# A change to a kernel

A Trainium2 kernel in raw Bass. Each change is traced through the code before it is run; then its result is given, and at the end why.

## The inputs

From the reference program:

~~~python
D_MODEL = 1024
BATCH = 1
SEQ = 1024
DEPTH = 1
DEC_BATCH = 8
DEC_SEQ = 4
PAST_LEN = 8192
PAGE_SIZE = 128
SSM_D_INNER = 1536
SSM_HEAD_DIM = 64
SSM_HEADS = SSM_D_INNER // SSM_HEAD_DIM
SSM_GROUPS = 4
SSM_HEADS_PER_GROUP = SSM_HEADS // SSM_GROUPS
SSM_STATE = 128
SSM_CONV = 4
SSM_CHUNK = 128
SSM_CONV_DIM = SSM_D_INNER + 2 * SSM_GROUPS * SSM_STATE
GM_WIDTH = 512
GM_GROUPS = 4
GM_GROUP_DIM = GM_WIDTH // GM_GROUPS
GM_CHUNK = 128
IN_DIM = SSM_D_INNER + SSM_CONV_DIM + SSM_HEADS + 2 * GM_WIDTH
MEM_LEN = 256
MEM_HEADS = 4
MEM_HEAD_DIM = D_MODEL // MEM_HEADS
MOE_GROUPS = 4
MOE_EXPERTS_PER_GROUP = 4
MOE_EXPERTS = MOE_GROUPS * MOE_EXPERTS_PER_GROUP
MOE_TOP_K = 2
MOE_D_FF = 512
MOE_BLOCK = 128
NORM_EPS = 1e-6
kernel_name = 'hybrid_ssd_gmlp_hmoe_decode_step'
~~~

The reference program's inputs, by name, type and shape:

~~~text
x_prompt: float32 [1, 1024, 1024]
x_sample: float32 [8, 4, 1024]
mem_prompt: float32 [1, 256, 1024]
state_ssm: float32 [1, 8, 24, 64, 128]
state_conv: float32 [1, 8, 3, 2560]
cache_mem_k: float32 [1, 8, 256, 4, 256]
cache_mem_v: float32 [1, 8, 256, 4, 256]
norm_mix: float32 [1, 1024]
w_in: float32 [1, 1024, 5144]
conv_w: float32 [1, 4, 2560]
conv_b: float32 [1, 2560]
dt_bias: float32 [1, 24]
a_log: float32 [1, 24]
d_skip: float32 [1, 24]
ssm_norm: float32 [1, 1536]
w_a_proj: float32 [1, 1536, 1024]
gm_ln_g: float32 [1, 512]
gm_ln_b: float32 [1, 512]
gm_ws: float32 [1, 4, 128, 128]
gm_bs: float32 [1, 4, 128]
w_b_proj: float32 [1, 512, 1024]
w_gate: float32 [1, 1024, 2048]
b_gate: float32 [1, 2048]
w_out: float32 [1, 1024, 1024]
norm_mem: float32 [1, 1024]
norm_memkv: float32 [1, 1024]
w_mem_q: float32 [1, 1024, 1024]
w_mem_k: float32 [1, 1024, 1024]
w_mem_v: float32 [1, 1024, 1024]
w_mem_o: float32 [1, 1024, 1024]
norm_ffn: float32 [1, 1024]
w_router_group: float32 [1, 1024, 4]
b_router_group: float32 [1, 4]
w_router_expert: float32 [1, 1024, 16]
b_router_expert: float32 [1, 4, 4]
w_expert_gate: float32 [1, 16, 1024, 512]
w_expert_up: float32 [1, 16, 1024, 512]
w_expert_down: float32 [1, 16, 512, 1024]
norm_final: float32 [1024]
~~~

## The kernel

This version passes the check below. Parts that the changes do not touch are left out, as marked.

~~~python
from contextlib import ExitStack
import numpy as np
import concourse.bass as bass
import concourse.mybir as mybir
from concourse.alu_op_type import AluOpType as ALU
ACT = mybir.ActivationFunctionType
AX = mybir.AxisListType.X
F32 = mybir.dt.float32
I32 = mybir.dt.int32
U32 = mybir.dt.uint32
F32R = mybir.dt.float32r
P = 128
BANK = 512
D = 1024
SEQ = 1024
NB, LS = 8, 4
NS = NB * LS
T = SEQ + NS
NC = SEQ // P
NT = NC + 1
TP = NT * P
DK = D // P
H, HD, G, R, N = 24, 64, 4, 6, 128
DI = H * HD
# ... lines 25 to 35 left out
FF = 512
# ... lines 37 to 47 left out
    def __init__(self, eng, sem, base=0):
        self.eng, self.sem, self.base, self.n = eng, sem, base, 0
    def done(self, ins):
        self.n += 1
        ins.then_inc(self.sem, 1)
        self.eng.wait_ge(self.sem, self.base + self.n)
# ... lines 54 to 77 left out
    def sem(self, name):
        s = self.nc.alloc_semaphore(name)
        self.sems.append(s)
        return s
# ... lines 82 to 92 left out
    ps = g.psum
# ... lines 94 to 124 left out
    nc, ps = g.nc, g.psum
# ... lines 126 to 192 left out
def matmul3(nc, out, ah, al, w_h, w_l, start, stop):
    nc.tensor.matmul(out, ah, w_h, start=start, stop=False)
    nc.tensor.matmul(out, ah, w_l, start=False, stop=False)
    return nc.tensor.matmul(out, al, w_h, start=False, stop=stop)
# ... lines 197 to 203 left out
class RowsIn:
    RING = 3
    def __init__(self, g, ctx):
        self.g = g
        self.x, self.gain = g.x_ring, g.gain_row[:]
        self.w, w_at = g.sb_at("r_w", [P, 2, DK, BANK], ctx=ctx)
        self.turned = TurnedIn(g, w_at)
        self.s_x = [g.sem(f"r_x_loaded{i}") for i in range(self.RING)]
        self.s_gain = g.sem("r_gain_loaded")
        self.s_w0 = [g.sem(f"r_first_w_loaded{i}") for i in range(DK // 2)]
        self.w_in = g.d["w_in"][0].rearrange("(k p) n -> p k n", p=P)
# ... lines 215 to 220 stand in the diff
        g = self.g
        for i, (name, n) in enumerate((("conv_w", CONV * CF), ("conv_b", CF))):
# ... lines 223 to 229 left out
    def load_rows(self, sp):
        g = self.g
        for dst, name in ((g.dtb[:], "dt_bias"), (g.dskip[:], "d_skip"), (g.lng[:], "gm_ln_g"),
                          (g.lnb[:], "gm_ln_b"), (g.bs[:].rearrange("p g t -> p (g t)"), "gm_bs")):
            sp.dma_start(dst, g.flat[name].partition_broadcast(P)).then_inc(self.s_row, 16)
    def load_x(self, sp, t):
        d, q = self.g.d, t % self.RING
        src = d["x_prompt"][0][t * P:(t + 1) * P, :] if t < NC else d["x_sample"].rearrange("b t n -> (b t) n")
        sp.dma_start(self.x[0:src.shape[0], q, :], src).then_inc(self.s_x[q], 16)
    def load(self, sp):
        self.load_x(sp, 0)
        sp.dma_start(self.gain, self.g.flat["norm_mix"].partition_broadcast(P)).then_inc(self.s_gain, 16)
        for p in range(DK // 2):
            sp.dma_start(self.w[:, 0, 2 * p:2 * p + 2, :], self.w_in[:, 2 * p:2 * p + 2, COL_V:COL_V + BANK]
# ... lines 244 to 246 left out
def stage_rows(g, first):
    nc, ps = g.nc, g.psum
    hh, hl = g.hT_high, g.hT_low
    x, gr, w, w_in = first.x, first.gain, first.w, first.w_in
    RING = first.RING
    NZ = DI // BANK
    TA, TB = 6, 3
    with ExitStack() as ctx:
        wh = g.sb("r_w_high", [P, DK, BANK], F32R, ctx=ctx)
        wl = g.sb("r_w_low", [P, DK, BANK], F32R, ctx=ctx)
# ... lines 257 to 259 left out
        zs = g.sb("r_z", [P, 3, BANK], ctx=ctx)
        junk = zs[:, 0:2, :].rearrange("p b n -> p (b n)")
        dtT = g.sb("r_dtT", [H, TP], ctx=ctx)
        st = g.sb("r_stats", [P, NT, 6], ctx=ctx)
        mv = g.sb("r_mv", [P, NT, 2], ctx=ctx)
        rs = g.sb("r_rstd", [P, NT], ctx=ctx)
# ... lines 266 to 270 left out
        s_at, s_ahr, s_alr, s_ast = (g.sem("r_acs_" + n) for n in ("turned", "high", "low", "stored"))
        s_sq, s_ms, s_xr, s_xn, s_tr, s_xz = (g.sem("r_x_" + n) for n in (
            "squared", "mean", "rstd", "normed", "turned", "padded"))
        s_w = [g.sem(f"r_w_loaded{i}") for i in range(2)]
        s_wdt = g.sem("r_wdt_loaded")
        s_mm = g.sem("r_product")
        s_ev = g.sem("r_evacuated")
        s_zst = [g.sem(f"r_z_stored{i}") for i in range(3)]
# ... lines 279 to 283 left out
        s_v = g.sem("r_v_chain")
        s_vm = g.sem("r_v_stats")
        s_vo = g.sem("r_v_out")
        s_vr = g.sem("r_v_rstd")
        s_act = g.sem("r_act")
        s_hh, s_hl = g.sem("r_act_high"), g.sem("r_act_low")
# ... lines 290 to 296 stand in the diff
            return w[:, j % 2, 2 * p:2 * p + 2, :].rearrange("p k n -> p (k n)")
        def tile(t, c):
            return t[:, :, c * P:(c + 1) * P]
        def turned(c):
            b = TB if c % 2 else TA
            return ps[:, b:b + 2, :].rearrange("p b (k t) -> p (b k) t", t=P)
        first_col = [COL_V] + [j * BANK for j in range(NZ)]
        block = ctx.enter_context(nc.Block("rows"))
        @block.sync
        def _(sp):
# ... lines 307 to 309 left out
            sp.dma_start(w[:, 1], w_in[:, :, first_col[1]:first_col[1] + BANK]).then_inc(s_w[1], 16)
            for t in range(RING, NT):
                sp.wait_ge(s_tr, t - RING + 1)
                if t == NC:
                    sp.wait_ge(s_xz, 1)
                first.load_x(sp, t)
                if t == RING:
# ... lines 317 to 324 stand in the diff
            sp.dma_start(g.out["gv"], g.v[0:NS, NT - 1, :]).then_inc(g.s_out, g.stored())
            sp.wait_ge(s_ahr, 2)
            for i in range(2):
# ... lines 328 to 332 left out
        def _(pe):
            def turn(t):
                pe.wait_ge(s_xn, t + 1)
                if t >= 2:
                    pe.wait_ge(s_hl, t - 1)
                b = TB if t % 2 else TA
                for k in range(DK):
                    tr = nc.tensor.transpose(ps[:, b + k // 4, (k % 4) * P:(k % 4 + 1) * P],
                                             x[:, t % RING, k * P:(k + 1) * P], g.ident[:])
                tr.then_inc(s_tr, 1)
# ... lines 343 to 346 left out
            def turn_state():
                pe.wait_ge(s_ve, 1)
                for f in range(CF):
# ... lines 350 to 373 stand in the diff
                        turn_vectors()
                    if n == 2:
                        turn_state()
# ... lines 377 to 379 left out
                            tr = nc.tensor.transpose(ps[:, 6, t * H:(t + 1) * H], dtT[:, t * P:(t + 1) * P],
                                                     g.ident[0:H, 0:H])
                        tr.then_inc(s_dt, 1)
                if j == 0:
                    pe.wait_ge(s_dl, 1)
                    pe.wait_ge(s_ve, 2)
                    for n in range(3):
                        for k in range(DK):
                            xs_ = slice(n * SLAB, (n + 1) * SLAB)
                            mm = matmul3(nc, ps[0:H, 3 + n, 0:SLAB], wdth[:, k, :], wdtl[:, k, :],
                                         hh[:, k, xs_], hl[:, k, xs_], k == 0, k == DK - 1)
                    mm.then_inc(s_dtT, 1)
                if j == 1:
                    pe.wait_ge(s_dta, 4)
                    a = g.dta[:, 0:NC, :].rearrange("p c h -> p (c h)")
                    nc.tensor.matmul(ps[:, 4, 0:NC * H], g.tri[:], a, start=True, stop=True)
                    nc.tensor.matmul(ps[0:NS, 4, NC * H:NT * H], g.btri[:], g.dta[0:NS, NC, :], start=True, stop=True)
                    nc.tensor.matmul(ps[:, 5, 0:NC * H], g.ones[:], a, start=True, stop=True)
                    nc.tensor.matmul(ps[0:NS, 5, NC * H:NT * H], g.same[:], g.dta[0:NS, NC, :],
                                     start=True, stop=True).then_inc(s_cum, 1)
                if j == 2:
                    pe.wait_ge(s_dta, 5)
                    for t in range(NC):
# ... lines 403 to 406 left out
        def _(act):
# ... lines 408 to 414 left out
            def decays():
                act.wait_ge(s_dta, 5)
                nc.scalar.activation(g.eacs[:], g.acs[:], ACT.Exp)
# ... lines 418 to 423 stand in the diff
                nc.scalar.activation(ah[:, 0, :], src, ACT.Copy).then_inc(s_ahr, 1)
                act.wait_ge(s_alr, 1)
                nc.scalar.activation(ah[:, 1, :], ah[:, 0, :].bitcast(F32), ACT.Copy, scale=-1.0)
                nc.scalar.activation(al[:, 1, :], al[:, 0, :].bitcast(F32), ACT.Copy, scale=-1.0).then_inc(s_ahr, 1)
            def w_high(j):
                if j:
                    act.wait_ge(s_w[j % 2], 16 * ((j + 1) // 2))
                for p in range(PW):
# ... lines 432 to 438 stand in the diff
                nc.scalar.activation(piece(wh, p), raw(0, p), ACT.Copy).then_inc(s_wh, 1)
            def square(t):
# ... lines 441 to 444 left out
            def high(c):
                act.wait_ge(s_tr, c + 1)
                nc.scalar.activation(tile(hh, c), turned(c), ACT.Copy).then_inc(s_hh, 1)
# ... lines 448 to 460 left out
            for j in range(NZ + 1):
                for c in range(NT):
# ... lines 463 to 475 stand in the diff
                    else:
                        if c == NT - 5:
                            act.wait_ge(s_stt, 1)
                        nc.scalar.activation(g.v[:, c, :], ps[:, n % 3, :], ACT.Gelu).then_inc(s_ev, 1)
# ... lines 480 to 483 left out
                if j == 1:
                    decays()
# ... lines 486 to 496 stand in the diff
                dve.wait_ge(s_xr, t + 1)
                nc.vector.scalar_tensor_tensor(x[:, t % RING, :], x[:, t % RING, :], xs[:, t:t + 1], gr,
                                               ALU.mult, ALU.mult).then_inc(s_xn, 1)
            def low(c):
                dve.wait_ge(s_hh, c + 1)
                nc.vector.tensor_tensor(tile(hl, c), turned(c), tile(hh, c).bitcast(F32), ALU.subtract).then_inc(s_hl, 1)
            def w_low_piece(j, p):
                dve.wait_ge(s_wh, j * PW + p + 1)
                nc.vector.tensor_tensor(piece(wl, p), raw(j, p), piece(wh, p).bitcast(F32),
                                        ALU.subtract).then_inc(s_wl, 1)
            def w_low(j):
                for p in range(PW):
# ... lines 509 to 518 left out
            low(1)
            dve.wait_ge(s_dh, 1)
            nc.vector.tensor_tensor(wdtl[:], wdt[:], wdth[:].bitcast(F32), ALU.subtract).then_inc(s_dl, 1)
# ... lines 522 to 527 stand in the diff
                    nc.vector.tensor_copy(g.veca[:], ps[:, VB, 0:VEC_A])
                    nc.vector.tensor_copy(g.vecb[:], ps[:, VB, VEC_A:VEC_A + VEC_B])
                    gates = VEC_A + VEC["b_gate"]
# ... lines 531 to 552 left out
            for dst, b in ((g.acs, 4), (tot, 5)):
                nc.vector.tensor_copy(dst[:, 0:NC, :], ps[:, b, 0:NC * H].rearrange("p (c h) -> p c h", h=H))
                op = nc.vector.tensor_copy(dst[0:NS, NC, :], ps[0:NS, b, NC * H:NT * H])
            ch.done(op)
            ch.done(nc.vector.tensor_tensor(t2[:], tot[:], g.acs[:], ALU.subtract))
            dve.wait_ge(s_act, 4)
            ch.done(nc.vector.tensor_tensor(g.dte[:], g.dt[:], t1[:], ALU.mult))
            w_low(3)
            dve.wait_ge(s_ahr, 1)
# ... lines 562 to 578 stand in the diff
                pool.wait_ge(s_sq, t + 1)
                nc.gpsimd.tensor_scalar(xs[:, t:t + 1], xs[:, t:t + 1], 1.0 / D, EPS, ALU.mult, ALU.add).then_inc(s_ms, 1)
                pool.wait_ge(s_ms, t + 1)
                nc.gpsimd.tensor_tensor(xs[:, t:t + 1], xs[:, t:t + 1], g.mhalf[:, 0:1], ALU.pow).then_inc(s_xr, 1)
                if t == NC - 2:
                    pool.wait_ge(s_tr, NC - RING + 1)
                    nc.gpsimd.memset(x[:, NC % RING, :], 0.0).then_inc(s_xz, 1)
            pool.wait_ge(s_vm, NT)
            nc.gpsimd.tensor_scalar(rs[:], mv[:, :, 1], 1.0, EPS, ALU.mult, ALU.add).then_inc(s_vm, 1)
            pool.wait_ge(s_vm, NT + 1)
            nc.gpsimd.tensor_tensor(rs[:], rs[:], g.mhalf[:, 0:NT], ALU.pow).then_inc(s_vr, 1)
# ... lines 590 to 593 left out
def stage_turned(g, first):
    nc, ps = g.nc, g.psum
    hh, hl = g.hT_high, g.hT_low
    WT, GB = 6, 7
    with ExitStack() as ctx:
        w, s_w = first.w, first.s_w
        wh = g.sb("t_w_high", [P, 2, DK, P], F32R, ctx=ctx)
        wl = g.sb("t_w_low", [P, 2, DK, P], F32R, ctx=ctx)
# ... lines 602 to 607 left out
        s_gw, s_gws, s_gz, s_gt, s_gT, s_gm, s_gb, s_gu = (g.sem("g_" + n) for n in (
            "w_loaded", "ws_loaded", "zeroed", "w_turned", "w_ready", "product", "biased", "gated"))
        s_mm = g.sem("t_product")
        s_wh, s_wl = g.sem("t_w_high_ready"), g.sem("t_w_low_ready")
# ... lines 612 to 622 left out
        block = ctx.enter_context(nc.Block("turned"))
# ... lines 624 to 626 left out
        def _(sp):
            sp.dma_start(wr[:], g.d["gm_ws"][0].rearrange("g t s -> t g s")).then_inc(s_gw, 16)
            def pair(i):
                for q in range(2):
                    sp.wait_ge(s_wl, i * 2 + q + 1)
# ... lines 632 to 642 left out
            for j in range(GMF):
                sp.wait_ge(s_wl, CF + j + 1)
# ... lines 645 to 650 left out
        def _(pe):
            def tile(f):
                q = f % 2
                pe.wait_ge(s_wl, f + 3)
                pe.wait_ge(s_pf, f + 1)
                for n in range(3):
                    x = slice(n * SLAB, (n + 1) * SLAB)
                    for k in range(DK):
                        mm = matmul3(nc, ps[:, 3 * q + n, 0:SLAB], wh[:, q, k, :], wl[:, q, k, :],
                                     hh[:, k, x], hl[:, k, x], k == 0, k == DK - 1)
                mm.then_inc(s_mm, 1)
            def gating(c):
                if c:
                    pe.wait_ge(s_gb, c)
                for gg in range(G):
                    if c < NC:
# ... lines 667 to 686 left out
            for c in range(NC):
# ... lines 688 to 694 left out
            gating(NC)
# ... lines 696 to 703 left out
        def _(act):
            act.sem_inc(s_pf, 2)
            def high(f, n, q):
                act.wait_ge(s_w[q], n * 16)
                nc.scalar.activation(wh[:, q], w[:, q], ACT.Copy).then_inc(s_wh, 1)
# ... lines 709 to 711 left out
            with act.Fori(0, CF // 2) as i:
                for q in range(2):
                    act.wait_ge(s_mm, i * 2 + q + 1)
# ... lines 715 to 723 left out
                for q in range(2):
                    act.wait_ge(s_co, i * 2 + q + 3)
                    nc.scalar.activation(ca[:, q, 0:SEQ], ca[:, q, 0:SEQ], ACT.Silu)
                    nc.scalar.activation(g.xbs[:, i * 2 + q, :].rearrange("p (b j) -> p b j", j=LS),
                                         sample_view(ca[:, q, :], 0, LS), ACT.Silu).then_inc(s_so, 1)
# ... lines 729 to 731 left out
            for f in range(GMF):
                act.wait_ge(s_mm, CF + f + 1)
                for n in range(3):
                    a = nc.scalar.activation(g.uT[:, f, n * SLAB:(n + 1) * SLAB], ps[:, 3 * (f % 2) + n, 0:SLAB], ACT.Gelu)
# ... lines 736 to 741 left out
        def _(dve):
            nc.vector.memset(cb[:, :, 0:CONV - 1], 0.0).then_inc(s_z, 1)
            dve.sem_inc(s_co, 2)
            dve.sem_inc(s_wl, 2)
# ... lines 746 to 748 left out
            def low(f, q):
                dve.wait_ge(s_wh, f + 1)
                nc.vector.tensor_tensor(wl[:, q], w[:, q], wh[:, q].bitcast(F32), ALU.subtract).then_inc(s_wl, 1)
# ... lines 752 to 774 left out
            with dve.Fori(1, NC + 1) as i:
# ... lines 776 to 811 left out
def stage_ssd(g):
    nc, ps = g.nc, g.psum
    hh, hl = g.hT_high, g.hT_low
# ... lines 815 to 818 left out
    STEPS = NC * G
# ... lines 820 to 822 left out
    with ExitStack() as ctx:
# ... lines 824 to 840 left out
        rs = g.sb("s_rs", [P, G], ctx=ctx)
        w = g.sb("s_w", [P, 2, DK, P], ctx=ctx)
        wh = g.sb("s_w_high", [P, 2, DK, P], F32R, ctx=ctx)
        wl = g.sb("s_w_low", [P, 2, DK, P], F32R, ctx=ctx)
# ... lines 845 to 859 left out
        s_wh, s_wl = g.sem("s_w_high_ready"), g.sem("s_w_low_ready")
# ... lines 861 to 864 left out
        def before(c, gg, k, first, do):
            if gg >= k:
                do(c, gg - k)
            elif not first:
# ... lines 869 to 873 left out
        def chunks(eng, body):
            body(0, True, False)
            with eng.Fori(1, NC - 1) as c:
                body(c, False, False)
            body(NC - 1, False, True)
# ... lines 879 to 881 left out
        def _(sp):
# ... lines 883 to 886 left out
            def load_z(c, gg):
                sp.dma_start(zin[:, gg, :], g.z_scr[c][:, gg * XW:(gg + 1) * XW]).then_inc(s_zin[gg], 16)
# ... lines 889 to 900 left out
            def body(c, first, last_):
                for gg in range(G):
# ... lines 903 to 906 left out
                    elif not last_:
# ... lines 908 to 917 left out
                    if gg % 2 and not last_:
                        i = 2 * c + gg // 2
                        sp.wait_ge(s_wl, i + 1)
# ... lines 921 to 930 left out
            for gg in range(G):
                store_y(NC - 1, gg)
# ... lines 933 to 938 left out
        def _(pe):
# ... lines 940 to 959 left out
            def turn(c, gg):
                n, q = c * 4 + gg, gg % 2
                pe.wait_ge(s_yn, n + G + 1)
                pe.wait_ge(s_ye, n + 4)
                pe.wait_ge(s_xr, min(n + 5, STEPS) if isinstance(c, int) else n + 5)
                for j in range(3):
                    tr = nc.tensor.transpose(ps[:, TR, j * P:(j + 1) * P], yn[:, q, j * P:(j + 1) * P], g.ident[:])
                tr.then_inc(s_yt, 1)
# ... lines 968 to 979 left out
            def gate(c, s):
                q, n = s // 3, s % 3
                if n == 0:
                    pe.wait_ge(s_wl, c * 2 + q + 1)
                pe.wait_ge(s_ge, c * 6 + s + 1)
                x = slice(n * SLAB, (n + 1) * SLAB)
                for k in range(DK):
                    mm = matmul3(nc, ps[:, GB + s % 2, 0:SLAB], wh[:, q, k, :], wl[:, q, k, :],
# ... lines 988 to 1012 left out
        def _(act):
# ... lines 1014 to 1018 left out
            def high(i, q, n):
                act.wait_ge(s_w[q], n * 16)
                nc.scalar.activation(wh[:, q], w[:, q], ACT.Copy).then_inc(s_wh, 1)
            def rows(c, gg):
                n, q = c * 4 + gg, gg % 2
                act.wait_ge(s_tx, n + 1)
                act.wait_ge(s_st, n + 1)
                nc.scalar.copy(xrb[:, q, :], ps[:, TR, :]).then_inc(s_xr, 1)
# ... lines 1027 to 1037 left out
            def scale(c, gg):
# ... lines 1039 to 1042 left out
                nc.scalar.activation(yn[:, q, :], yz[:, gg, :], ACT.Copy, scale=rs[:, gg:gg + 1]).then_inc(s_yn, 1)
# ... lines 1044 to 1086 left out
            for q in range(2):
                act.wait_ge(s_gst[q], 16 * NC)
        @block.vector
        def _(dve):
# ... lines 1091 to 1093 left out
            def low(i, q):
                dve.wait_ge(s_wh, i + 1)
                nc.vector.tensor_tensor(wl[:, q], w[:, q], wh[:, q].bitcast(F32), ALU.subtract).then_inc(s_wl, 1)
# ... lines 1097 to 1141 left out
        def _(pool):
# ... lines 1143 to 1167 left out
            def rstd(c, gg):
# ... lines 1169 to 1172 left out
                nc.gpsimd.tensor_tensor(rs[:, gg:gg + 1], ss[:, gg:gg + 1], g.mhalf[:, 0:1], ALU.pow).then_inc(s_rs, 1)
# ... lines 1174 to 1182 left out
def stage_ssd_sample(g, merge):
    nc, ps, c = g.nc, g.psum, NC
# ... lines 1185 to 1190 left out
    TB, ST = (0, 2), 5
    E0, D0, M0, S0, K0 = 0, XF * NB, XF * NB + H, XF * NB + H + NB, XF * NB + H + NB + R
    with ExitStack() as ctx:
# ... lines 1194 to 1234 left out
        def _(sp):
# ... lines 1236 to 1239 left out
            for gg in range(G):
                sp.dma_start(zin[gg * NS:(gg + 1) * NS, :], g.z_scr[c][0:NS, gg * XW:(gg + 1) * XW]).then_inc(s_z, 16)
# ... lines 1242 to 1265 left out
        def _(pe):
            own = g.ident[0:NS, 0:NS]
            for gg in range(G):
                rows = slice(gg * NS, (gg + 1) * NS)
# ... lines 1270 to 1297 left out
            def turn(u):
                pe.wait_ge(s_h0[u % RING], 16 * (u // RING + 1))
                if u < 2:
                    pe.wait_ge(s_xd, 1)
                    pe.wait_ge(s_xt, 1)
                    pe.wait_ge(s_bs, 1)
                else:
                    pe.wait_ge(s_hc, u - 1)
                for b in range(NB):
                    tr = nc.tensor.transpose(ps[:, TB[u % 2] + b // 4, (b % 4) * P:(b % 4 + 1) * P], h0[:, u % RING, b, :],
                                             g.ident[:])
                tr.then_inc(s_ht, 1)
# ... lines 1310 to 1440 left out
class MergeIn:
    KT = XF + GMF
# ... lines 1443 to 1452 left out
def stage_merge(g, first, query_w):
    nc, ps, d = g.nc, g.psum, g.d
    yh, yl = g.y_parts
    uh, ul = g.u_parts
    KT, KS = first.KT, first.KS
    with ExitStack() as ctx:
        g.sb("m_w_place", [P, KT, P], ctx=ctx)
        w = first.w
        wh = g.sb("m_w_high", [P, KT, P], F32R, ctx=ctx)
        wl = g.sb("m_w_low", [P, KT, P], F32R, ctx=ctx)
# ... lines 1463 to 1468 left out
        s_wh, s_wl = g.sem("m_w_high_ready"), g.sem("m_w_low_ready")
        s_mm = g.sem("m_product")
# ... lines 1471 to 1477 left out
        def _(sp):
            def weights(f, q):
                sp.wait_ge(s_wl, f * 2 + q + 1)
# ... lines 1481 to 1503 left out
        def _(pe):
            def product(m, q, acts):
                ah, al = ((uh, ul), (yh, yl))[q]
                pe.wait_ge(s_wl, m + 3)
                pe.wait_ge(s_pr, m + 1)
                kt = XF if q else GMF
                for n in range(3):
                    x = slice(n * SLAB, (n + 1) * SLAB)
                    for k in range(kt):
                        if n == 0:
                            acts(k)
                        j = (0 if q else XF) + k
                        mm = matmul3(nc, ps[:, 3 * q + n, 0:SLAB], wh[:, j, :], wl[:, j, :], ah[:, k, x], al[:, k, x],
                                     k == 0, k == kt - 1)
                mm.then_inc(s_mm, 1)
            product(0, 0, lambda k: pe.wait_ge(s_sl, k + 1))
            product(1, 1, lambda k: pe.wait_ge(s_sl, GMF + k + 1))
# ... lines 1521 to 1524 left out
        def _(act):
            def w_high(f, q):
                act.wait_ge(s_w[q], f * 16 + 16)
                act.wait_ge(s_mm, f * 2 + q + 1)
                nc.scalar.activation(wh[:, KS[q]], w[:, KS[q]], ACT.Copy, scale=0.5).then_inc(s_wh, 1)
            act.sem_inc(s_mm, 2)
# ... lines 1531 to 1540 left out
            def tile(i, s, more):
                f = i * 2 + s
                if more:
                    for q in range(2):
                        w_high(f + 1, q)
                act.wait_ge(s_ad, f + 1)
                act.dma_start(g.merged_scr[f], mo[:, s, :]).then_inc(s_st[s], 16)
# ... lines 1548 to 1553 left out
        def _(dve):
            def w_low(f, q):
                dve.wait_ge(s_wh, f * 2 + q + 1)
                nc.vector.scalar_tensor_tensor(wl[:, KS[q]], w[:, KS[q]], 0.5, wh[:, KS[q]].bitcast(F32),
                                               ALU.mult, ALU.subtract).then_inc(s_wl, 1)
            def gated(f, q):
                dve.wait_ge(s_mm, f * 2 + q + 3)
# ... lines 1561 to 1563 left out
            dve.sem_inc(s_wl, 2)
            dve.sem_inc(s_pr, 2)
            w_low(0, 0)
            for t in range(GMF):
                dve.wait_ge(s_sh, t + 1)
                nc.vector.tensor_tensor(ul[:, t], g.uT[:, t], uh[:, t].bitcast(F32), ALU.subtract).then_inc(s_sl, 1)
            w_low(0, 1)
            for t in range(XF):
                dve.wait_ge(s_sh, GMF + t + 1)
                nc.vector.tensor_tensor(yl[:, t], g.yT[:, t], yh[:, t].bitcast(F32), ALU.subtract).then_inc(s_sl, 1)
# ... lines 1574 to 1587 left out
def stage_add_rows(g, tag, act_T, w, x):
    nc, ps = g.nc, g.psum
    PW = 4
    with ExitStack() as ctx:
        wh = g.sb("a_w_high", [P, DK, BANK], F32R, ctx=ctx)
        wl = g.sb("a_w_low", [P, DK, BANK], F32R, ctx=ctx)
        ah = g.sb("a_act_high", [P, DK, TP], F32R, ctx=ctx)
        al = g.R1_low
        s_mm = g.sem(tag + "_product")
        s_ad = g.sem(tag + "_added")
        s_ah, s_al = g.sem(tag + "_act_high"), g.sem(tag + "_act_low")
        s_wh, s_wl, s_wf = (g.sem(tag + n) for n in ("_w_high", "_w_low", "_w_parts_used"))
        block = ctx.enter_context(nc.Block(tag))
        def tile(t, c):
            return t[:, :, c * P:(c + 1) * P]
# ... lines 1603 to 1605 left out
        def _(pe):
            for j in range(2):
                for c in range(NT):
# ... lines 1609 to 1613 left out
                    for k in range(DK):
                        if c == 0 and k % 2 == 0:
                            pe.wait_ge(s_wl, PW * j + k // 2 + 1)
                        mm = matmul3(nc, ps[:, n % 4, :], tile(ah, c)[:, k, :], tile(al, c)[:, k, :], wh[:, k, :],
                                     wl[:, k, :], k == 0, k == DK - 1)
                        if j == 0 and c == NT - 1 and k % 2 and k < DK - 1:
                            mm.then_inc(s_wf, 1)
                    mm.then_inc(s_mm, 1)
        @block.scalar
        def _(act):
            def w_high(j, p):
                if j and p < PW - 1:
                    act.wait_ge(s_wf, p + 1)
                elif j:
                    act.wait_ge(s_mm, NT)
                nc.scalar.activation(piece(wh, p), piece(w[:, j], p), ACT.Copy).then_inc(s_wh, 1)
# ... lines 1630 to 1639 left out
        def _(dve):
            def w_low(j, p):
                dve.wait_ge(s_wh, j * PW + p + 1)
                nc.vector.tensor_tensor(piece(wl, p), piece(w[:, j], p), piece(wh, p).bitcast(F32),
                                        ALU.subtract).then_inc(s_wl, 1)
            def low(c):
                dve.wait_ge(s_ah, c + 1)
                nc.vector.tensor_tensor(tile(al, c), tile(act_T, c), tile(ah, c).bitcast(F32), ALU.subtract).then_inc(s_al, 1)
# ... lines 1648 to 1652 left out
            for j in range(2):
                for c in range(NT):
# ... lines 1655 to 1658 left out
                    dve.wait_ge(s_mm, n + 1)
                    o = x[:, c, j * BANK:(j + 1) * BANK]
                    nc.vector.tensor_tensor(o, o, ps[:, n % 4, :], ALU.add).then_inc(s_ad, 1)
def stage_out_query(g, x, x_dram, w, qT, qT_at, kv_at):
    nc, ps, d = g.nc, g.psum, g.d
    wv = d["w_out"][0].rearrange("(k p) n -> p k n", p=P)
    wq = d["w_mem_q"][0].rearrange("(k p) n -> p k n", p=P)
    PW, AP_, MB, TB = 4, 3, 4, 6
    TPP = NT // AP_
    with ExitStack() as ctx:
        wh = g.alias("v_w_high", [P, DK, BANK], qT_at + DK * BANK * 4)
        wl = g.alias("v_w_low", [P, DK, BANK], kv_at)
# ... lines 1671 to 1678 left out
        s_w = [[g.sem(f"v_w_loaded{j}_{p}") for p in range(PW)] for j in range(2)]
# ... lines 1680 to 1682 left out
        s_z, s_az, s_mm, s_ad, s_ah, s_al, s_wh, s_wl, s_wf = (g.sem("v_" + n) for n in (
            "x_padded", "act_padded", "product", "added", "act_high", "act_low", "w_high", "w_low", "w_parts_used"))
        s_sq, s_ms, s_rs, s_xn, s_tr, s_hh, s_hl = (g.sem("v_" + n) for n in (
            "squared", "mean", "rstd", "normed", "turned", "h_high", "h_low"))
        s_uh, s_ul, s_um, s_pf = (g.sem("v_q_" + n) for n in ("w_high", "w_low", "product", "read"))
# ... lines 1688 to 1690 left out
        def rows(c):
            return P if c < NC else NS
# ... lines 1693 to 1696 left out
        def turned(c):
            return ps[:, TB:TB + 2, :].rearrange("p b (k t) -> p (b k) t", t=P)[:, :, 0:rows(c)]
        @block.sync
        def _(sp):
            def load_w(j, p):
                sp.dma_start(w[:, 2 * p:2 * p + 2, :], wv[:, 2 * p:2 * p + 2, j * BANK:(j + 1) * BANK]).then_inc(s_w[j][p], 16)
# ... lines 1703 to 1711 left out
            for p in range(PW):
                sp.wait_ge(s_wl, p + 1)
# ... lines 1714 to 1729 left out
        def _(pe):
            def product(j, c):
                n = j * NT + c
                if j == 0:
                    pe.wait_ge(s_al, c + 1)
                if n >= MB:
                    pe.wait_ge(s_ad, n - MB + 1)
                for k in range(DK):
                    if c == 0 and k % 2 == 0:
                        pe.wait_ge(s_wl, PW * j + k // 2 + 1)
                    mm = matmul3(nc, ps[0:rows(c), n % MB, :], ah[:, k, cols(c)], al[:, k, cols(c)], wh[:, k, :],
                                 wl[:, k, :], k == 0, k == DK - 1)
                    if j == 0 and c == NT - 1 and k % 2 and k < DK - 1:
                        mm.then_inc(s_wf, 1)
                mm.then_inc(s_mm, 1)
            def turn(c):
                pe.wait_ge(s_xn, c + 1)
                pe.wait_ge(s_hl, c)
                for k in range(DK):
                    tr = nc.tensor.transpose(ps[:, TB + k // 4, (k % 4) * P:(k % 4 + 1) * P],
                                             xn[:, c % 2, k * P:(k + 1) * P], g.ident[:])
                tr.then_inc(s_tr, 1)
            def query(f, q, first):
                pe.wait_ge(s_ul, f + 3)
                pe.wait_ge(s_pf, f + 1)
                for n in range(3):
                    if first:
# ... lines 1757 to 1759 left out
                        pe.wait_ge(s_hl, 3 * n + 3)
# ... lines 1761 to 1777 left out
        def _(act):
            act.sem_inc(s_pf, 2)
            def w_high(j, p):
                if j:
                    act.wait_ge(s_w[j][p], 16)
                if j and p < PW - 1:
                    act.wait_ge(s_wf, p + 1)
                elif j:
                    act.wait_ge(s_mm, NT)
                nc.scalar.activation(piece(wh, p), piece(w, p), ACT.Copy).then_inc(s_wh, 1)
# ... lines 1788 to 1796 left out
            def h_high(c):
                act.wait_ge(s_tr, c + 1)
                nc.scalar.activation(ah[:, :, cols(c)], turned(c), ACT.Copy).then_inc(s_hh, 1)
# ... lines 1800 to 1829 left out
        def _(dve):
            dve.sem_inc(s_ul, 2)
            def w_low(j, p):
                dve.wait_ge(s_wh, j * PW + p + 1)
                nc.vector.tensor_tensor(piece(wl, p), piece(w, p), piece(wh, p).bitcast(F32),
                                        ALU.subtract).then_inc(s_wl, 1)
            def low(c):
                dve.wait_ge(s_ah, c + 1)
                nc.vector.tensor_tensor(al[:, :, cols(c)], act_T[:, :, cols(c)], ah[:, :, cols(c)].bitcast(F32),
                                        ALU.subtract).then_inc(s_al, 1)
# ... lines 1840 to 1881 left out
def stage_memory(g, kT, vr):
    nc, ps, d = g.nc, g.psum, g.d
    wkv = [d[n][0].rearrange("(k p) n -> p k n", p=P) for n in ("w_mem_k", "w_mem_v")]
    KT, PB, RING, PW = 0, 4, 4, 4
    with ExitStack() as ctx:
        w = g.sb("k_w", [P, RING, 2, BANK], ctx=ctx)
        wh = g.sb("k_w_high", [P, 2, DK, BANK], F32R, ctx=ctx)
        wl = g.sb("k_w_low", [P, 2, DK, BANK], F32R, ctx=ctx)
# ... lines 1890 to 1897 left out
        s_wh, s_wl, s_mm, s_ev, s_tr, s_ka = (g.sem("k_" + x) for x in (
            "w_high", "w_low", "product", "read", "turned", "kT_lower"))
        block = ctx.enter_context(nc.Block("memory"))
        def turned(t):
            return ps[:, KT + 2 * t:KT + 2 * t + 2, :].rearrange("p b (k m) -> p (b k) m", m=P)
# ... lines 1903 to 1933 left out
        def _(pe):
# ... lines 1935 to 1940 left out
            def product(n):
                j, t = n // MT, n % MT
                pe.wait_ge(s_ml, min(n + 1, MT))
                if n >= 4:
                    pe.wait_ge(s_ev, n - 3)
                for k in range(DK):
                    if t == 0 and k % 2 == 0:
                        pe.wait_ge(s_wl, PW * j + k // 2 + 1)
                    mm = matmul3(nc, ps[:, PB + n % 4, :], mh[:, k, t * P:(t + 1) * P], ml_[:, k, t * P:(t + 1) * P],
                                 wh[:, j % 2, k, :], wl[:, j % 2, k, :], k == 0, k == DK - 1)
                mm.then_inc(s_mm, 1)
# ... lines 1952 to 2020 left out
def stage_attention(g, qT, kT, vr, oT, mem_o):
    nc, ps, d = g.nc, g.psum, g.d
    k_in = d["cache_mem_k"][0].rearrange("b m h e -> b m (h e)")
    v_in = d["cache_mem_v"][0].rearrange("b m h e -> b m (h e)")
    S, PT, O, KS, SS, OS = 0, 2, 3, 4, 6, 7
    PAIRS = NC * 2
    with ExitStack() as ctx:
# ... lines 2028 to 2038 left out
        st = g.sb("d_stats", [P, 4], ctx=ctx)
        own = g.sb("d_own_tokens", [P, NB], ctx=ctx)
        s_k = [g.sem(f"d_k_loaded{i}") for i in range(2)]
        s_v = [g.sem(f"d_v_loaded{i}") for i in range(2)]
# ... lines 2043 to 2069 left out
        def _(pe):
# ... lines 2071 to 2080 left out
            def turn(m):
                pe.wait_ge(s_pn, m + 1)
                pe.wait_ge(s_pc, m)
                for i in range(2):
                    for t in range(MT):
                        tr = nc.tensor.transpose(ps[:, PT, i * ML + t * P:i * ML + (t + 1) * P],
                                                 pr[:, m % 2, i, t * P:(t + 1) * P], g.ident[:])
                tr.then_inc(s_pt, 1)
# ... lines 2089 to 2256 left out
def stage_router(g, x, m):
    nc, ps, d = g.nc, g.psum, g.d
    NR = NG + NE
    RING = 3
    LG, PR, CN, TB = 6, 7, 0, 1
    NCOL = NBLK + 1
    PAIRS = 2 * NT
    with ExitStack() as ctx:
# ... lines 2265 to 2309 left out
        s_c, s_c2, s_v, s_x, s_p, s_pr, s_tb, s_oh = (g.sem("o_" + n) for n in (
# ... lines 2311 to 2360 left out
        def _(pe):
            def turn(t):
                b = 2 * (t % RING)
                pe.wait_ge(s_xg, t + 1)
                if t >= RING:
                    if (t - RING) % 2:
                        pe.wait_ge(s_hd, (t - RING) // 2 + 1)
                    else:
                        pe.wait_ge(s_ha, (t - RING) // 2 + 1)
                for k in range(DK):
                    tr = nc.tensor.transpose(ps[:, b + k // 4, (k % 4) * P:(k % 4 + 1) * P],
                                             xg[:, t % RING, k * P:(k + 1) * P], g.ident[:])
                tr.then_inc(s_tr, 1)
# ... lines 2374 to 2421 left out
        def _(dve):
# ... lines 2423 to 2432 left out
            def turned(t):
                dve.wait_ge(s_tr, t + 1)
                if t >= RING:
                    dve.wait_ge(s_lt, t - RING + 1)
                b = 2 * (t % RING)
                nc.vector.tensor_copy(hT[:, t % RING].rearrange("p k t -> p (k t)"),
                                      ps[:, b:b + 2, :].rearrange("p b t -> p (b t)")).then_inc(s_hd, 1)
# ... lines 2440 to 2524 left out
PC = DK * FF // 2
PIECES = 6
# ... lines 2527 to 2539 left out
def stage_experts(g, m):
    nc, ps, d = g.nc, g.psum, g.d
    X, GA, UP, HT, DN = 0, 2, 3, 4, 5
    with ExitStack() as ctx:
        raw, s_w = g.pieces, g.s_piece
        wh = g.sb("e_w_high", [P, PIECES, PC], F32R, ctx=ctx)
        wl = g.sb("e_w_low", [P, PIECES, PC], F32R, ctx=ctx)
        tab = m.tab
        idx = g.sb("e_idx", [P, 1], U32, ctx=ctx)
        rows = g.sb("e_rows", [P, 1], U32, ctx=ctx)
# ... lines 2550 to 2553 left out
        hh = g.sb("e_h", [P, FF], ctx=ctx)
# ... lines 2555 to 2561 left out
        s_wh, s_wl, s_dh, s_dl, s_xt, s_xh, s_xl, s_g, s_u, s_sg, s_h, s_ht, s_hh, s_hl, s_dn, s_oc, s_o, s_of = (
# ... lines 2563 to 2631 left out
        def _(pe):
            pe.sem_inc(s_xt, 1)
            def turn(b):
                pe.wait_ge(s_x, b * 16 + 16)
                pe.wait_ge(s_xl, b)
                for k in range(DK):
                    tr = nc.tensor.transpose(ps[:, X + k // 4, (k % 4) * P:(k % 4 + 1) * P],
                                             xb[:, k * P:(k + 1) * P], g.ident[:])
                tr.then_inc(s_xt, 1)
            def product(bank, ah, al, p, kt, n, col, split):
                for k in range(kt):
                    half = k // (kt // 2)
                    if k % (kt // 2) == 0:
                        split(half)
                    q, at = p + half, (k % (kt // 2)) * n + col
                    w_h, w_l = wh[:, q, at:at + BANK], wl[:, q, at:at + BANK]
                    nc.tensor.matmul(ps[:, bank, :], ah[:, k, :], w_h, start=(k == 0), stop=False)
                    nc.tensor.matmul(ps[:, bank, :], ah[:, k, :], w_l, start=False, stop=False)
                    mm = nc.tensor.matmul(ps[:, bank, :], al[:, k, :], w_h, start=False, stop=(k == kt - 1))
                return mm
# ... lines 2652 to 2691 left out
        def _(act):
            def copy_(dst, src):
                return nc.scalar.activation(dst, src, ACT.Copy)
            def turned(b):
                act.wait_ge(s_xt, b + 2)
                act.wait_ge(s_u, b)
                copy_(xh[:].rearrange("p k t -> p (k t)"), flat(ps[:, X:X + 2, :])).then_inc(s_xh, 1)
# ... lines 2699 to 2753 left out
        def _(dve):
            def turned(b):
                dve.wait_ge(s_xh, b + 1)
                nc.vector.tensor_tensor(xl[:].rearrange("p k t -> p (k t)"), flat(ps[:, X:X + 2, :]),
                                        xh[:].bitcast(F32).rearrange("p k t -> p (k t)"), ALU.subtract).then_inc(s_xl, 1)
# ... lines 2759 to 2800 left out
def stage_final(g, x, m):
    nc = g.nc
    RING = 3
    with ExitStack() as ctx:
# ... lines 2805 to 2813 left out
        def rows(c):
            return P if c < NC else NS
# ... lines 2816 to 2859 left out
def build(nc, d, out, stages=99):
# ... lines 2861 to 2869 left out
    g.z_scr = nc.dram_tensor("z_scr", [NT, P, DI], F32, kind="Internal").ap()
# ... lines 2871 to 2926 left out
                g.lng = g.sb("lng", [P, GM], ctx=vs)
                g.lnb = g.sb("lnb", [P, GM], ctx=vs)
# ... lines 2929 to 3006 left out
~~~

## The check

Each version is built for the chip and then run in the instruction-level simulator with its race detector on. The run must end, and the outputs must be finite and agree with the reference within bounds. A version can fail by a data race, a semaphore race, a deadlock, NaN or inf, wrong values, a read of memory that it has not written, or a refusal by the build. The simulator fills memory that was never written with NaN and refuses most reads of bytes that still belong to an earlier tile.

## Change 1, to the kernel above

~~~diff
--- before.py
+++ after.py
@@ -215,6 +215,7 @@
         vec = g.lasts.rearrange("p f r -> p (f r)")
         self.va, self.vb = vec[0:VEC_A, 0:P], vec[0:VEC_B, P:2 * P]
         self.alog = vec[:, 2 * P:2 * P + H]
+        self.sample = vec[:, 2 * P + H:2 * P + H + DK * NS].rearrange("p (k t) -> p k t", t=NS)
         self.state = g.v[0:3 * NB, NT - 5:NT, :].rearrange("p t n -> p (t n)")
         self.s_vec, self.s_alog, self.s_row = (g.sem("r_" + n) for n in ("vec_loaded", "alog_loaded", "rows_loaded"))
     def load_vectors(self, sp):
@@ -290,7 +291,10 @@
         s_wh, s_wl, s_wf = g.sem("r_w_high_ready"), g.sem("r_w_low_ready"), g.sem("r_w_parts_used")
         s_dh, s_dl = g.sem("r_wdt_high_ready"), g.sem("r_wdt_low_ready")
         s_vt, s_stt, s_ve, s_aexp = g.sem("r_vec_turned"), g.sem("r_state_turned"), g.sem("r_vec_read"), g.sem("r_alog_exp")
+        s_hr, s_vs = g.sem("r_sample_raw"), g.sem("r_sample_v_stored")
         PW, VB = 4, 5
+        QC = P // NS
+        sample = first.sample
         def piece(t, p):
             return t[:, 2 * p:2 * p + 2, :].rearrange("p k n -> p (k n)")
         def raw(j, p):
@@ -317,8 +321,10 @@
                     first.load_rows(sp)
             for j in range(2, NZ + 1):
                 sp.wait_ge(s_wl, PW * (j - 1))
+                sp.wait_ge(s_mm, (j - 1) * NT)
                 sp.dma_start(w[:, j % 2], w_in[:, :, first_col[j]:first_col[j] + BANK]).then_inc(s_w[j % 2], 16)
             sp.wait_ge(s_wl, PW * NZ)
+            sp.wait_ge(s_mm, NZ * NT)
             for q in range(2):
                 first.turned.load(sp, q, slice(COL_XBC + q * P, COL_XBC + (q + 1) * P))
             sp.wait_ge(s_vo, NT)
@@ -350,24 +356,40 @@
                     tr = nc.tensor.transpose(ps[:, VB, f * 3 * NB:(f + 1) * 3 * NB], first.state[:, f * P:(f + 1) * P],
                                              g.ident[0:3 * NB, 0:3 * NB])
                 tr.then_inc(s_stt, 1)
+            def sample_product(j, n):
+                if j == 0:
+                    pe.wait_ge(s_hr, 1)
+                pe.wait_ge(s_ev, n - 2)
+                for k in range(DK):
+                    for i in range(QC):
+                        mm = nc.tensor.matmul(ps[i * NS:(i + 1) * NS, n % 3, 0:P], sample[:, k, :],
+                                              w[:, j % 2, k, i * P:(i + 1) * P], start=(k == 0), stop=(k == DK - 1),
+                                              tile_position=(0, i * NS))
+                mm.then_inc(s_mm, 1)
+            def product(j, c):
+                n = j * NT + c
+                if j == 0:
+                    pe.wait_ge(s_hl, c + 1)
+                if n >= 3:
+                    pe.wait_ge(s_ev, n - 2)
+                for k in range(DK):
+                    if c == 0 and k % 2 == 0:
+                        pe.wait_ge(s_wl, PW * j + k // 2 + 1)
+                    if n == 0 and k == DK // 2:
+                        turn(1)
+                    mm = matmul3(nc, ps[:, n % 3, :], tile(hh, c)[:, k, :], tile(hl, c)[:, k, :], wh[:, k, :],
+                                 wl[:, k, :], k == 0, k == DK - 1)
+                    if c == NC - 1 and k % 2 and k < DK - 1:
+                        mm.then_inc(s_wf, 1)
+                mm.then_inc(s_mm, 1)
             turn(0)
             for j in range(NZ + 1):
                 for c in range(NT):
                     n = j * NT + c
-                    if j == 0:
-                        pe.wait_ge(s_hl, c + 1)
-                    if n >= 3:
-                        pe.wait_ge(s_ev, n - 2)
-                    for k in range(DK):
-                        if c == 0 and k % 2 == 0:
-                            pe.wait_ge(s_wl, PW * j + k // 2 + 1)
-                        if n == 0 and k == DK // 2:
-                            turn(1)
-                        mm = matmul3(nc, ps[:, n % 3, :], tile(hh, c)[:, k, :], tile(hl, c)[:, k, :], wh[:, k, :],
-                                     wl[:, k, :], k == 0, k == DK - 1)
-                        if c == NT - 1 and k % 2 and k < DK - 1:
-                            mm.then_inc(s_wf, 1)
-                    mm.then_inc(s_mm, 1)
+                    if c == NC:
+                        sample_product(j, n)
+                    else:
+                        product(j, c)
                     if j == 0 and c + 2 < NT:
                         turn(c + 2)
                     if n == 1:
@@ -418,6 +440,9 @@
                 act.wait_ge(s_dta, 6)
                 nc.scalar.activation(g.etot[:], tot[:], ACT.Exp)
                 nc.scalar.activation(t1[:], t2[:], ACT.Exp).then_inc(s_act, 1)
+            def slot_stores(m):
+                use = m // 3
+                return 16 * (use + (QC - 1) * (use // 3 if m % 3 == 2 else 0))
             def sums_high():
                 act.wait_ge(s_at, 1)
                 src = ps[0:H, 6:8, :].rearrange("p b t -> p (b t)")
@@ -432,7 +457,7 @@
                     if j and p < PW - 1:
                         act.wait_ge(s_wf, (j - 1) * (PW - 1) + p + 1)
                     elif j:
-                        act.wait_ge(s_mm, j * NT)
+                        act.wait_ge(s_mm, j * NT - 1)
                     nc.scalar.activation(piece(wh, p), raw(j, p), ACT.Copy).then_inc(s_wh, 1)
             def w_high_first(p):
                 act.wait_ge(first.s_w0[p], 16)
@@ -463,13 +488,27 @@
                     n = j * NT + c
                     if j == 0 and c + 3 < NT:
                         square(c + 3)
-                    if c == NT - 1 and j < NZ:
+                    if c == NC - 1 and j < NZ:
                         w_high(j + 1)
                     act.wait_ge(s_mm, n + 1)
-                    if j:
+                    if c == NC:
+                        if j:
+                            act.wait_ge(s_zst[2], slot_stores(n - NT))
+                        nc.scalar.activation(zs[:, 2, 0:P], ps[:, n % 3, 0:P], ACT.Silu if j else ACT.Gelu).then_inc(s_ev, 1)
+                        act.wait_ge(s_ev, n + 1)
+                        for i in range(QC):
+                            if j:
+                                act.dma_start(g.z_scr[c, 0:NS, (j - 1) * BANK + i * P:(j - 1) * BANK + (i + 1) * P],
+                                              zs[i * NS:(i + 1) * NS, 2, 0:P]).then_inc(s_zst[2], 16)
+                            else:
+                                act.dma_start(g.v[0:NS, NC, i * P:(i + 1) * P],
+                                              zs[i * NS:(i + 1) * NS, 2, 0:P]).then_inc(s_vs, 16)
+                    elif j:
                         m = n - NT
+                        if m == 2:
+                            act.wait_ge(s_vs, 16 * QC)
                         if m >= 3:
-                            act.wait_ge(s_zst[m % 3], 16 * (m // 3))
+                            act.wait_ge(s_zst[m % 3], slot_stores(m))
                         nc.scalar.activation(zs[:, m % 3, :], ps[:, n % 3, :], ACT.Silu).then_inc(s_ev, 1)
                         act.wait_ge(s_ev, n + 1)
                         act.dma_start(g.z_scr[c, :, (j - 1) * BANK:j * BANK], zs[:, m % 3, :]).then_inc(s_zst[m % 3], 16)
@@ -486,11 +525,12 @@
                 if j == 2:
                     sums_high()
             for s in range(3):
-                act.wait_ge(s_zst[s], 16 * (NZ * NT // 3))
+                act.wait_ge(s_zst[s], slot_stores(NZ * NT + s))
         @block.vector
         def _(dve):
             nc.vector.memset(g.acs[:, NC, :], 0.0)
             nc.vector.memset(dtT[:, T:TP], 0.0).then_inc(s_dte, 1)
+            nc.vector.memset(mv[:, NC, :], 0.0)
             nc.vector.memset(tot[:, NC, :], 0.0).then_inc(s_pad, 1)
             dve.wait_ge(s_pad, 1)
             def normed(t):
@@ -522,6 +562,9 @@
             for c in range(2, NT):
                 if c + 1 < NT:
                     normed(c + 1)
+                if c == NC:
+                    dve.wait_ge(s_hh, NT)
+                    nc.vector.tensor_copy(sample, turned(c)[:, :, 0:NS]).then_inc(s_hr, 1)
                 low(c)
                 if c == 3:
                     dve.wait_ge(s_vt, 1)
@@ -562,17 +605,23 @@
             nc.vector.tensor_tensor(al[:, 0, :], ps[0:H, 6:8, :].rearrange("p b t -> p (b t)"),
                                     ah[:, 0, :].bitcast(F32), ALU.subtract).then_inc(s_alr, 1)
             dve.wait_ge(s_ev, NT)
+            def rows(c):
+                return P if c < NC else NS
             for c in range(NT):
-                nc.vector.bn_stats(st[:, c, :], g.v[:, c, :]).then_inc(s_v, 1)
+                n = rows(c)
+                if c == NC:
+                    dve.wait_ge(s_vs, 16 * QC)
+                nc.vector.bn_stats(st[0:n, c, :], g.v[0:n, c, :]).then_inc(s_v, 1)
                 dve.wait_ge(s_v, c + 1)
-                nc.vector.bn_aggr(mv[:, c, :], st[:, c, :]).then_inc(s_vm, 1)
+                nc.vector.bn_aggr(mv[0:n, c, :], st[0:n, c, :]).then_inc(s_vm, 1)
             dve.wait_ge(s_vr, 1)
             vc = Chain(dve, s_v, NT)
             for c in range(NT):
-                vc.done(nc.vector.tensor_scalar(g.v[:, c, :], g.v[:, c, :], mv[:, c, 0:1], rs[:, c:c + 1],
-                                                ALU.subtract, ALU.mult))
-                vc.done(nc.vector.tensor_tensor(g.v[:, c, :], g.v[:, c, :], g.lng[:], ALU.mult))
-                nc.vector.tensor_tensor(g.v[:, c, :], g.v[:, c, :], g.lnb[:], ALU.add).then_inc(s_vo, 1)
+                n = rows(c)
+                v = g.v[0:n, c, :]
+                vc.done(nc.vector.tensor_scalar(v, v, mv[0:n, c, 0:1], rs[0:n, c:c + 1], ALU.subtract, ALU.mult))
+                vc.done(nc.vector.tensor_tensor(v, v, g.lng[0:n], ALU.mult))
+                nc.vector.tensor_tensor(v, v, g.lnb[0:n], ALU.add).then_inc(s_vo, 1)
         @block.gpsimd
         def _(pool):
             for t in range(NT):
~~~

### Trace

1. Hunks in order.
- `RowsIn`: new view `self.sample`, columns 280:536 of flattened `g.lasts`, viewed [P, 8, 32].
- Semaphores `s_hr` and `s_vs`; `QC` = 128/32 = 4.
- SP: extra waits on `s_mm` before reloading `w[:, j % 2]` and before `first.turned.load`.
- PE: `c == NC` becomes `sample_product`, using raw fp32 `w` and `sample`, four column tiles, `ps[.., n % 3, 0:P]`. The other tiles go to `product`, and `s_wf` moves to `c == NC - 1`.
- ACT: `slot_stores`; the last `w_high` wait is `j * NT - 1` and the call moves to `c == NC - 1`; sample evacuation goes to `zs[:, 2, 0:P]`, then four DMAs to `g.v` or `g.z_scr`. The final waits change.
- DVE: memset of `mv[:, NC]`, a copy into `sample` incrementing `s_hr`, and 32-row statistics and normalisation for tile 8.

2. Sizes. D=1024 gives DK=8; NC=8, NT=9, NS=32, NZ=1536/512=3, so j runs 0..3. `sample` needs 2*128+24+256 = 536 columns of `g.lasts`. The allocation of `g.lasts` is left out. Its other views end at column 280, so within `vec` nothing overlaps.

3. Is the new matmul legal? The stationary operand is [128, 32] and the moving one [128, 128] fp32. Output `ps[i*32:(i+1)*32, n % 3, 0:128]` starts at 0/32/64/96 and matches `tile_position=(0, i * NS)`. The Trainium skill's tensor-engine page states that the column comes from the output's start partition. Four groups are open in one bank, each with `start=(k == 0)`. Could one start clear another's partial sum? The PSUM page puts the zero region at bank × written quadrants, and each i has its own quadrant, so the sums survive.

4. PSUM slots. n for samples is 8, 17, 26, 35, and each n % 3 = 2. `pe.wait_ge(s_ev, n - 2)` at n=8 waits for 6, which is the evacuation of n=5, the bank's prior user. At n=35 it waits for 33, which covers n=32. Each sample evacuation increments `s_ev` once, so the numbering holds.

5. Raw `w` lifetime. The load of j=2 into slot 0 waits `s_mm >= 9`, which means sample_product(0) is complete. For j=3 it waits 18, after sample_product(1). `first.turned.load` waits 27, after sample_product(2) on slot 0. Slot 1 is still read by sample_product(3), n=35: does the turned load for q=1 overwrite it? `TurnedIn(g, w_at)` begins at `w_at`; its two [P, DK, P] buffers take 2*4 KiB = 8 KiB if packed as `stage_turned` uses them, against 16 KiB for slot 0. The passing code loads there while raw slot 1 may still feed the split of j=3, under a wait of only `PW * NZ` = 12, so it stays in slot 0.

6. Who orders `w` before sample_product's read? product(j, 0) waits on `s_wl` through piece 3. `s_wl` follows `s_wh`, and that follows the DMA wait. PE has therefore passed this chain.

7. `w_high` earlier. For j=1 it is called at j=0, c=7. Pieces 0..2 wait `s_wf` 1, 2, 3, which come from product(0,7) at k=1,3,5. Piece 3 waits `s_mm` 8, which is product(0,7). Could ACT block PE? product(0,7) needs `s_ev` 5, and ACT has already evacuated seven tiles. For j=3 the last piece waits 26, which is product(2,7); raw slot 1 was loaded after `s_mm` 18. No cycle appears. Sample products do not touch `wh` or `wl`, so one fewer count is sufficient.

8. Store counts. Slot 2: m=5 waits 16, m=8 waits 32. Four sample stores bring it to 96. m=11 gives 16*(3+3) = 96. m=17 gives 16*(5+3) = 128, then 192; m=20 gives 192. m=26 gives 224, then 288, and the final `slot_stores(29)` = 16*(9+9) = 288. Slots 0 and 1 finish at 144. Every wait asks for the full total issued, so shared in-flight DMAs cannot satisfy it early. For j=0, slot 2 is outside `junk`, and m=2 waits `s_vs` 64 before reuse.

9. `g.v` tile 8. The state view covers rows 0:24 of tiles 4..8. ACT still waits `s_stt` at c=4, before the sample DMAs. DVE waits `s_vs` 64 before bn_stats of rows 0:32. `mv` rows 32:128 are zero from the memset, ordered by `s_pad`, so `rs` stays finite. Printed readers of `z_scr` tile 8 and `g.v` tile 8 take 0:NS; the gating reader is left out.

10. The removed wait. Before, PE at c=8, j=0 performed `pe.wait_ge(s_hl, c + 1)`, that is 9. `sample_product` instead waits `s_hr` 1. DVE at c=8 does `dve.wait_ge(s_hh, NT)`, then the `sample` copy with `s_hr`, then `low(c)`, which writes `tile(hl, 8)` and increments `s_hl` to 9. So `s_hr` comes before that write.

11. Who still reads `hl` tile 8 in this block? Directly after the c loop of j=0 PE waits `s_dl` 1 and `s_ve` 2 and runs matmul3 over `hl[:, k, xs_]` with three slabs. Together they span the 1056 tokens, 352 each, so n=2 covers 704:1056. Columns 1024:1056 are exactly tile 8's sample columns.

12. Is there another edge to `s_hl` 9? PE's turn(8) waits `s_hl` 7; product(0,7) waits 8. `s_ev` 6 on ACT concerns tile 5. `s_dl` is incremented after low(1), before the c loop. `s_ve` 2 is the read of state from bank 5; its DVE line is left out. The sibling `s_ve` 1 lies at c==3 in the loop, and turn_state is issued at n=2, so an in-loop read would precede low(8) and give no cover. Only placement after low(8) would close this.

13. Effect. low(8) usually finishes during the 32 fp32 sample matmuls, so values may look right, but on the printed waits nothing orders the DVE write of `hl` against PE's read. A race detector that follows semaphores would see it.

14. PSUM banks 6,7 for turned(8): the sample copy follows ACT's `s_hh` 9 and precedes low(8), so the two engines do not collide.

15. Ranking. The store counts, raw-weight reuse and quadrant groups close. The open fault is the lost `s_hl` 9 ahead of the dt product, a read/write pair on `hl` tile 8 between DVE and PE. It is met at the end of j=0, before anything doubtful downstream. The forecast is a data race, with residual doubt over where the unseen `s_ve` increment stands.

Verdict before the run: it fails with a data race (chance of passing: 27 in 100).

### Result

The version failed with a data race.

~~~text
RaceCondition: Single-core race (core 0)
READ(hT_low_56) without proper synchronization with prior op WRITE(hT_low_56) which is DVE instruction #32, but this READ is only synchronized with DVE instructions through #31.
Prior Instruction I-1653 : DVE TensorTensor wait:S[r_act_high]>=9 out=[dt.float32r@hT_low_56_set+1024:[[9216, 128], [1152, 8], [1, 128]]] in=[dt.float32@psum_set+3072:[[4096, 128], [1, 1024]], dt.float32@hT_high_55_set+1024:[[9216, 128], [1152, 8], [1, 128]]] op=AluOpType.subtract  update:S[r_act_low]++1
Current Instruction I-564 :  PE Matmult out=[dt.float32@psum_set+2560:[[4096, 24], [1, 352]]] in=[dt.float32r@hT_low_56_set+704:[[9216, 128], [1, 352]], dt.float32r@r_wdt_high_set:[[192, 128], [1, 24]]] start_tensor_calc=False stop_tensor_calc=False tile_size=(128, 32) tile_position=(0, 0) 
~~~

## Trying a fix

Steps 10 to 12 found this: the writer, DVE I-1653, is `low(8)`, waiting `r_act_high` 9 and incrementing `r_act_low`; the reader, PE I-564, is the dt product's slab from 704. The dt product itself needs `s_hl` 9, so the wait goes there.

~~~diff
--- before.py
+++ after.py
@@ -405,4 +405,5 @@
                 if j == 0:
                     pe.wait_ge(s_dl, 1)
+                    pe.wait_ge(s_hl, NT)
                     pe.wait_ge(s_ve, 2)
                     for n in range(3):
~~~

`low(8)` makes the ninth increment of `s_hl`, so the wait for `NT` orders its write, and through `s_hh` the write of `hh`, before the slabs. It needs only `turn(8)`, issued by PE at c = 6, and `high(8)`, so no cycle appears. The sample products keep waiting on `s_hr`. The remaining risk is a later fault in the stores, the column tiles or the left-out readers of `g.v`. Chance of passing: 85 in 100.

The patched version passed the check.

The run confirms the repair as a whole under the check; the patched version was not run on a chip. The wait cures the fault and gives up only the dt product's head start over `low(8)`, which was the fault. The forecast's "needs only `turn(8)`" is false: on DVE `low(8)` also stands behind `dve.wait_ge(s_dh, 1)` and `dve.wait_ge(s_vt, 1)`. The lines that raise these two semaphores are left out, so that no cycle appears rests on the passing run, which ended. Waiting in `sample_product` would also order the read.

## Why change 1 failed

Before the change, `pe.wait_ge(s_hl, c + 1)` ran for every tile of `j == 0`, so the trip at c = 8 also protected the dt product after the loop. After it, PE's last `s_hl` wait before the dt product is 8, in `product(0, 7)`.

The rule is the check's: a read must be synchronized with the prior write. The Trainium skill's architecture overview also says that the engines run in parallel and that unsynced access to the same memory is a real hazard. A chip could therefore take stale low parts; no run shows how often.

The trace in hindsight. The forecast before the first run was right. Steps 10 to 12 decided it and hold. Step 12 left `s_ve` open because its increment is not printed; the message settles that, since PE is ordered only through the DVE instruction before the write. Step 5 rests on a packing of `TurnedIn` that is left out, and step 13's "usually finishes" is a guess about timing that no run shows. The patched version passed with the code of step 5 unchanged.

To carry over. When one loop trip is moved to a new path with a different wait, list the waits the old trip made and find every later read or write on that engine that relied on them, here a slab that still reads the tile's `hl` after the loop.
